# A change to a kernel

A Trainium2 kernel in raw Bass. Each change is traced through the code before it is run; then its result is given, and at the end why.

## The inputs

From the reference program:

~~~python
D_MODEL = 1024
BATCH = 1
SEQ = 1024
DEPTH = 2
N_MIXERS = 3
EPS = 1e-6
D_FF = 4 * D_MODEL
MLSTM_HEADS = 4
MLSTM_DV = D_MODEL // MLSTM_HEADS
MLSTM_DQK = MLSTM_DV // 2
MLSTM_CHUNK = 128
GATE_SOFTCAP = 15.0
MLSTM_QK = MLSTM_HEADS * MLSTM_DQK
MLSTM_IN = 2 * MLSTM_QK + 2 * D_MODEL + 2 * MLSTM_HEADS
DIFF_HEADS = 8
DIFF_DH = D_MODEL // (2 * DIFF_HEADS)
DIFF_DV = 2 * DIFF_DH
Q_BLOCK = 128
ROPE_THETA = 10000.0
SSD_INNER = 2 * D_MODEL
SSD_HEADDIM = 64
SSD_HEADS = SSD_INNER // SSD_HEADDIM
SSD_GROUPS = 8
SSD_STATE = 128
SSD_CONV = 4
SSD_CHUNK = 128
SSD_BC = SSD_GROUPS * SSD_STATE
SSD_CONV_DIM = SSD_INNER + 2 * SSD_BC
SSD_IN = SSD_INNER + SSD_CONV_DIM + SSD_HEADS
kernel_name = 'hybrid_mlstm_diffattn_ssd_trunk'
~~~

The reference program's inputs, by name, type and shape:

~~~text
x: float32 [1, 1024, 1024]
ln_mix: float32 [2, 1024]
ln_mlp: float32 [2, 1024]
w_up: float32 [2, 1024, 4096]
w_down: float32 [2, 4096, 1024]
ln_f: float32 [1024]
mlstm_w_in: float32 [1, 1024, 3080]
mlstm_b_gate: float32 [1, 8]
mlstm_norm: float32 [1, 1024]
mlstm_w_out: float32 [1, 1024, 1024]
diff_w_in: float32 [1, 1024, 3072]
diff_lam: float32 [1, 4, 64]
diff_norm: float32 [1, 128]
diff_w_out: float32 [1, 1024, 1024]
ssd_w_in: float32 [0, 1024, 6176]
ssd_conv_w: float32 [0, 4, 4096]
ssd_conv_b: float32 [0, 4096]
ssd_dt_bias: float32 [0, 32]
ssd_A_log: float32 [0, 32]
ssd_D: float32 [0, 32]
ssd_norm: float32 [0, 2048]
ssd_w_out: float32 [0, 2048, 1024]
~~~

## The kernel

This version passes the check below. Parts that the changes do not touch are left out, as marked.

~~~python
import math
import concourse.bass as bass
from concourse import mybir
from contextlib import ExitStack
import numpy as np
D = 1024
S = 1024
P = 128
NT = D // P
HALF = S // 2
NB = S // P
DFF = 4 * D
MH = 4
MV = D // MH
# ... lines 15 to 43 left out
        self.engine, self.sem, self.base, self.n = engine, sem, 0, 0
# ... lines 45 to 52 left out
class Feed:
    def __init__(self, do, total):
        self.do, self.total, self.at = do, total, 0
    def __call__(self, n):
        end = min(self.at + n, self.total)
        self.do(self.at, end)
        self.at = end
def trunk(nc, x, ln_mix, ln_mlp, w_up, w_down, ln_f, m_w_in, m_b, m_norm, m_w_out,
# ... lines 61 to 79 left out
    UNITS = 8
    STAGES = 7
# ... lines 82 to 86 left out
    def half_stage(layer, unit, s, q):
        return 2 * STAGES * UNITS * layer + 2 * stage_of(unit, s) + q + 1
    def read_at(layer, unit, q):
        return 2 * (UNITS * layer + unit) + q + 1
# ... lines 91 to 118 left out
    def norm_at(e, half=1):
        return e + 1 + sum(e > by_halves or (e == by_halves and half == 1) for by_halves in (2, 4))
# ... lines 121 to 131 left out
    with ExitStack() as ctx:
        def sem(name):
            return ctx.enter_context(nc.semaphore(name))
        def sb(name, shape, dt=f32, stack=ctx):
            return stack.enter_context(nc.sbuf_tensor(name, shape, dt))
# ... lines 137 to 141 left out
        acc = sb("acc", [P, 2, HALF])
# ... lines 143 to 146 left out
        ident = sb("ident", [P, P])
# ... lines 148 to 154 left out
        rstd = sb("rstd", [P, NB])
# ... lines 156 to 164 left out
        with ExitStack() as s:
            fout = sb("fout", [P, NT, D], stack=s)
# ... lines 167 to 210 left out
        a11 = sb("a11", [P, 4, HALF])
# ... lines 212 to 215 left out
        RAW = {"a11": a11, "a12u": a12u, "a12d": a12d, "a21": a21, "a22u": a22u, "a22d": a22d, "s": s_blk}
# ... lines 217 to 229 left out
        sc, gate_in, rows = sq, relu, flat(acc[:, :, :])
# ... lines 231 to 236 left out
        g_li, g_nb = hnf[0:MH, 0:S], hnf[0:MH, S:2 * S]
        g_m = m_cur[0:MH, 0]
        g_out = m_cur[:, 1]
        gain = gains[:, 0:5 * NT].rearrange("p (e t) -> p e t", t=NT)
        ROW = [0, 2, 1, 3, 4]
# ... lines 242 to 245 left out
        dps = ctx.enter_context(nc.psum_tensor("dps", [P, 2, HALF], f32))
        aps = ctx.enter_context(nc.psum_tensor("aps", [P, 4, HALF], f32))
        mps = ctx.enter_context(nc.psum_tensor("mps", [P, 2, HALF], f32))
        def x_bank(q):
            return aps[:, 2 * q:2 * q + 2]
# ... lines 251 to 257 stand in the diff
        gate_ld = sem("gate_ld")
        x_ld = [sem(f"x_ld{d}") for d in range(NT)]
        w_ld = [sem("w_ld0"), sem("w_ld1")]
        w_split = sem("w_split")
        first_hi = sem("first_hi")
# ... lines 263 to 265 left out
        act_ready = sem("act_ready")
        emit_hi = sem("emit_hi")
        hid_ready = sem("hid_ready")
        raw_ld = {n: sem(f"{n}_ld") for n in ("a11", "a12u", "a12d", "a21", "a22u", "a22d")}
# ... lines 270 to 274 left out
        hs_done = sem("hs_done")
        p1_read, p2_read, p5_read, u2_read = sem("p1_read"), sem("p2_read"), sem("p5_read"), sem("u2_read")
# ... lines 277 to 283 left out
        rstd_ready, bc_done = sem("rstd_ready"), sem("bc_done")
# ... lines 285 to 300 left out
        first_swapped, first_rot = [sem("first_q_swapped"), sem("first_k_swapped")], sem("first_rot")
        vt_done, vt_ready = sem("vt_done"), sem("vt_ready")
        s_done, max_ready, exp_done = sem("s_done"), sem("max_ready"), sem("exp_done")
        comb_ready, t_done, t_out = sem("comb_ready"), sem("t_done"), sem("t_out")
        pv_done, o_out = sem("pv_done"), sem("o_out")
# ... lines 306 to 312 stand in the diff
        def _(sp):
            def load_panel(g, slot, src):
                if g is not None:
                    sp.wait_ge(w_split, g - 2)
                sp.dma_start(w_raw[:, slot], src).then_inc(w_ld[slot], 16)
# ... lines 318 to 320 left out
            def load_x(start, end):
                for d in range(start, end):
# ... lines 323 to 329 left out
            gcol0 = 2 * MH * MQ + 2 * D
# ... lines 331 to 341 left out
            def swap_first(j, half):
                cut = slice(half * HALF, (half + 1) * HALF)
# ... lines 344 to 347 left out
            def load_tables():
                sp.wait_ge(hs_done, half_stage(0, UNITS - 1, 4, 1))
# ... lines 350 to 367 left out
            def mixer_loads(layer):
                def six(i, first=False):
                    g = G_MIX[layer] + 6 * i
                    for p in range(6):
# ... lines 372 to 400 left out
                        if first and p == (1 if layer == 0 else 5):
                            sp.wait_ge(act_ready, 32 * layer + 16)
# ... lines 403 to 448 left out
            def load_b(layer, c, s):
                g = stage_of(2 * c, s)
                sp.wait_ge(hs_done, half_stage(layer, 0, g - 3, 1))
# ... lines 452 to 454 left out
            def a11_free(layer, unit):
                sp.wait_ge(a_added, added_at(layer, unit, "s2", 1))
                sp.wait_ge(a_ready, half_stage(layer, unit, 0, 1))
            def mlp_loads(layer):
# ... lines 459 to 471 left out
                sp.wait_ge(act_ready, 16 * (2 * layer + 2))
# ... lines 473 to 478 left out
                sp.wait_ge(a_ready, half_stage(layer, 0, 4, 1))
# ... lines 480 to 482 left out
                for c in range(4):
                    up, down = 2 * c, 2 * c + 1
                    if c > 0:
                        sp.wait_ge(a_ready, half_stage(layer, up - 1, 5, 1))
                        load_a("a22d", down_block(layer, c, 2, 2))
                        sp.wait_ge(a_ready, half_stage(layer, up - 1, 6, 1))
# ... lines 489 to 495 left out
                        sp.wait_ge(a_ready, half_stage(layer, up, 4, 1))
                        load_a("a21", down_block(layer, c, 2, 1))
                        load_b(layer, c, 6)
                    if c < 3:
                        sp.wait_ge(a_ready, half_stage(layer, up, 6, 1))
                        load_a("a22u", up_block(layer, c + 1, 2, 2))
                        sp.wait_ge(a_added, added_at(layer, up, "s4", 1))
                        sp.wait_ge(a_ready, half_stage(layer, up, 1, 1))
# ... lines 504 to 506 left out
                        sp.wait_ge(a_ready, half_stage(layer, down, 3, 1))
# ... lines 508 to 511 left out
                sp.wait_ge(a_ready, half_stage(layer, 6, 1, 1))
# ... lines 513 to 517 left out
            for n in range(NB):
                for j in range(2):
                    sp.wait_ge(f_out[j], n + 1)
                sp.dma_start(out_v[:, n], fout[:, n]).then_inc(out_st, 16)
            sp.wait_ge(out_st, 16 * NB)
        @block.gpsimd
        def _(pool):
            nc.gpsimd.memset(w_raw[:, 0], 0.0).then_inc(const_ok, 1)
            nc.gpsimd.memset(ident[:, :], 0.0).then_inc(pool_chain, 1)
# ... lines 527 to 540 left out
            def split(g, slot, use, first=False, piece=NT, free=None, to=None):
                hi, lo = (w_hi[:, slot], w_lo[:, slot]) if to is None else to
                pool.wait_ge(w_ld[slot], 16 * use)
                if not first:
                    pool.wait_ge(half_done, 2 * (g - 1) if free is None else free)
# ... lines 546 to 556 left out
            for n in range(2, 2 * NT):
# ... lines 558 to 560 left out
                nc.gpsimd.tensor_tensor(acc[:, n % 2], acc[:, n % 2], sq[:, n % 2], ALU.add).then_inc(x_added, 1)
# ... lines 562 to 633 left out
            def a_sums(layer, unit):
# ... lines 635 to 639 left out
                for q in range(2):
                    pool.wait_ge(a_ready, half_stage(layer, unit - 1, 4 if up else 5, q))
                    nc.gpsimd.tensor_tensor(half_of(s_blk, q), half_of(a21, q), half_of(RAW[a22], q),
                                            ALU.add).then_inc(a_added, 1)
                pool.wait_ge(raw_ld["a11"], loaded_at(layer, unit))
# ... lines 645 to 647 left out
                for q in range(2):
                    pool.wait_ge(a_ready, half_stage(layer, unit, s1_at, q))
# ... lines 650 to 652 left out
                for q in range(2):
                    pool.wait_ge(a_ready, half_stage(layer, unit, s2_at, q))
# ... lines 655 to 688 left out
        def _(pe):
            def half_panel(g, slot, half, hi, lo, ready=None, base=0, hooks={}, order=range(NT), taken=None, weights=None):
# ... lines 691 to 693 left out
                pe.wait_ge(evac, 2 * g + half - 1 if taken is None else taken)
# ... lines 695 to 724 left out
            def sum_squares(e, to=mps):
                pe.wait_ge(act_ready, 16 * (e + 1))
# ... lines 727 to 730 left out
            def broadcast_rstd(e, to=aps):
                pe.wait_ge(rstd_ready, norm_at(e))
# ... lines 733 to 737 left out
            def broadcast_half(e, half):
                pe.wait_ge(rstd_ready, norm_at(e, half))
# ... lines 740 to 744 left out
            def first_half_sums(e):
                pe.wait_ge(act_ready, 16 * e + 8)
                pe.wait_ge(p4_read, read_at(e // 2 - 1, UNITS - 1, 1))
                sum_half(0, aps[:, 3:4]).then_inc(ss_done, 1)
            def second_half_sums(e):
                pe.wait_ge(act_ready, 16 * (e + 1))
                sum_half(1).then_inc(ss_done, 1)
            def first_panels(g, e):
                half_panel(g, g % 2, 0, *one, act_ready, 16 * e, order=HIGH_FIRST)
                half_panel(g, g % 2, 1, *one, act_ready, 16 * e, order=HIGH_FIRST,
                           hooks={1: lambda: broadcast_half(e, 0), 5: lambda: second_half_sums(e)})
                half_panel(g + 1, (g + 1) % 2, 0, *one, hooks={2: lambda: broadcast_half(e, 1)})
# ... lines 757 to 766 left out
            def bank_free(layer, unit, s, q):
                n = UNITS * layer + unit
                if unit % 2 == 0:
                    if s == 0 and unit > 0:
                        pe.wait_ge(p4_read, read_at(layer, unit - 1, q))
                    elif s == 1 and unit > 0:
                        pe.wait_ge(p2_read, read_at(layer, unit - 1, q))
                    elif s == 1 and q == 1:
                        pe.wait_ge(bc_read, layer + 1)
                    elif s == 2:
                        pe.wait_ge(p2_read, read_at(layer, unit, q))
                    elif s == 3:
                        pe.wait_ge(p1_read, read_at(layer, unit, q))
                    elif s == 4:
                        pe.wait_ge(u2_read, read_at(layer, unit, q))
                    elif s == 5:
                        pe.wait_ge(p5_read, read_at(layer, unit, q))
                    elif s == 6:
                        pe.wait_ge(u3_read, read_at(layer, unit, q))
                else:
                    if s == 0:
                        pe.wait_ge(p4_read, read_at(layer, unit - 1, q))
                    elif s == 1:
                        pe.wait_ge(p3_read, read_at(layer, unit - 1, q))
                    elif s == 2:
                        pe.wait_ge(p1_read, read_at(layer, unit, q))
                    elif s == 3:
                        pe.wait_ge(u2_read, read_at(layer, unit, q))
                    elif s == 4:
                        pe.wait_ge(p5_read, read_at(layer, unit, q))
                    elif s == 5:
# ... lines 798 to 804 stand in the diff
                to = (x_bank if (UP_OUT if up else DOWN_OUT)[s] == "x" else z_bank)(q)
                new = (UP_NEW if up else DOWN_NEW)[s]
                pe.wait_ge(a_ready, half_stage(layer, unit, s, q))
                bank_free(layer, unit, s, q)
                for n in range(2):
                    for k in range(4):
                        if q == n == 0 and k % 2 == 0:
                            if up and unit > 0:
                                if k == 0:
                                    pe.wait_ge(b_ld[g % 3], B_LOADS[layer, unit // 2, s])
                            else:
                                pe.wait_ge(b_ready, b_at(layer, unit, s, k // 2))
                        wh, wl = A_HI[slot][:, 2 * k + n], A_LO[slot][:, 2 * k + n]
                        nc.tensor.matmul(to[:, n], wh, ring[:, 0, k], start=new and k == 0, stop=False,
                                         skip_group_check=not new)
                        nc.tensor.matmul(to[:, n], wl, ring[:, 0, k], start=False, stop=False,
# ... lines 821 to 829 stand in the diff
                    if n == 1:
                        sum_squares(e, dps)
# ... lines 832 to 842 stand in the diff
                g, slot, (hi, lo) = G_OUT[layer], G_OUT[layer] % 2, y_parts(layer)
                rh, rl = piece(hi, k, half), piece(lo, k, half)
                nc.tensor.matmul(dps[:, half], w_hi[:, slot, k], rh, start=(k == 0), stop=False)
                nc.tensor.matmul(dps[:, half], w_lo[:, slot, k], rh, start=False, stop=False)
                return nc.tensor.matmul(dps[:, half], w_hi[:, slot, k], rl, start=False, stop=(k == NT - 1))
# ... lines 848 to 857 left out
            def second_tiles(layer, half, start, end):
# ... lines 859 to 862 left out
                for k in range(start, end):
# ... lines 864 to 867 left out
                if end == NT:
# ... lines 869 to 883 left out
            for s in range(NT + 2):
# ... lines 885 to 893 left out
                if s == 0:
                    pe.wait_ge(gain_ld, 16 * 5)
                    n_rows = 6 * NT + 1
                    nc.tensor.transpose(mps[:, 1, 0:n_rows], gain_rows,
                                        ident[0:n_rows, 0:n_rows]).then_inc(gain_done, 1)
                if s >= 2:
# ... lines 900 to 902 left out
                    for half in range(2):
                        pe.wait_ge(act_ready, 2 * d + half + 1)
# ... lines 905 to 1082 left out
            pe.wait_ge(p2_read, read_at(0, UNITS - 1, 0))
# ... lines 1084 to 1102 left out
            attention_start(0, first=True)
            attention_first(0, head_feed(0, 0), first=True)
# ... lines 1105 to 1108 left out
            def last_rows(half):
                pe.wait_ge(on_ready, AH + half)
                for n in range(4):
                    last = nc.tensor.transpose(aps[:, 1 + 2 * half, n * P:(n + 1) * P], o8[:, 4 * half + n], ident[:, :])
# ... lines 1113 to 1129 left out
            second_tiles(1, 0, 7, NT)
            second_tiles(1, 1, 1, 2)
            last_rows(1)
            second_tiles(1, 1, 2, 7)
            late_tiles(1, 1)
# ... lines 1135 to 1167 stand in the diff
        @block.scalar
        def _(act):
            for j in range(2):
                act.dma_start(gbias[32 * j:32 * j + MH, 0:1],
                              m_b[0, MH * j:MH * (j + 1)].rearrange("(p t) -> p t", t=1)).then_inc(const_ld, 16)
            act.dma_start(lam[:, :, :], a_lam[0].partition_broadcast(P)).then_inc(const_ld, 16)
            act.wait_ge(gain_ready, 1)
            def emit(e, d, half, n, ready, value):
                cut = slice(half * HALF, (half + 1) * HALF)
# ... lines 1177 to 1179 left out
                elif e > 0:
                    act.wait_ge(act_ready, n - 1)
                src = h[:, d, cut]
                last = nc.scalar.activation((acc if e == 0 and d == 0 else sq)[:, half], src, ACT.Square)
                if e == 0:
                    last = nc.scalar.activation(piece(one[0], d, half), src, ACT.Copy,
                                                scale=gain[:, ROW[e], d:d + 1])
                elif half == tokens(1):
                    last = nc.scalar.activation(b_ring[d // 4][:, 0, d % 4], src, ACT.Copy,
                                                scale=gain[:, ROW[e], d:d + 1])
                last.then_inc(emit_hi, 1)
            ch = Chain(act, act_chain)
            def split_y(layer, between=None):
                for half in range(2):
                    if half == 1 and between is not None:
# ... lines 1195 to 1199 left out
                    for t in range(EARLY[layer], NT):
                        cut = slice(half * HALF, (half + 1) * HALF)
                        nc.scalar.activation(piece(one[0], t, half), h[:, t, cut], ACT.Copy).then_inc(ysplit, 1)
# ... lines 1203 to 1211 left out
            def a_split(layer, unit, j):
# ... lines 1213 to 1224 left out
                elif name == "a11":
                    act.wait_ge(raw_ld["a11"], loaded_at(layer, unit))
                else:
                    act.wait_ge(raw_ld[name], loaded_at_own(layer, c))
                if a >= 3:
                    act.wait_ge(hs_done, half_stage(layer, 0, 0, 0) + a - 3)
                elif a >= 1:
                    act.wait_ge(half_done, 2 * (G_OUT[layer] + 6 + a))
                nc.scalar.activation(kt_view(A_HI[a % 3]), half_of(RAW[name], q), ACT.Copy).then_inc(a_hi, 1)
            def b_split(layer, unit, s, q):
                g = stage_of(unit, s)
                if g >= 3:
                    act.wait_ge(hs_done, half_stage(layer, 0, g - 3, 1))
# ... lines 1238 to 1240 left out
                if unit == 0:
# ... lines 1242 to 1246 left out
                    if s == 5:
                        for n in range(2):
                            d = 4 + 2 * q + n
                            last = nc.scalar.activation(to[:, n], h_block(2, 2, q)[:, n], ACT.Copy,
                                                        scale=gain[:, ROW[2 * layer + 1], d:d + 1])
# ... lines 1252 to 1268 left out
            def minuend(layer, q):
                for n in range(2):
                    d = 2 * q + n
                    last = nc.scalar.activation(a22d[:, d], h_block(1, 2, q)[:, n], ACT.Copy,
                                                scale=gain[:, ROW[2 * layer + 1], d:d + 1])
                last.then_inc(x12_ready, 1)
            def copy_out(layer, unit, s, q):
                act.wait_ge(hs_done, half_stage(layer, unit, s, q))
                if s == 0:
                    nc.scalar.activation(tiles_of(h11, q), x_bank(q), ACT.Copy).then_inc(p1_read, 1)
                elif s == 2:
                    nc.scalar.activation(tiles_of(h22, q), z_bank(q), ACT.Copy).then_inc(p5_read, 1)
                elif s == 3:
                    nc.scalar.activation(tiles_of(h12, q), x_bank(q), ACT.Copy).then_inc(u2_read, 1)
            def square(layer, c, block, q):
                if block < 3:
                    act.wait_ge(relu_ready, relu_at(layer, c, block, q))
                else:
                    act.wait_ge(p4_read, read_at(layer, 2 * c, q))
                t = tiles_of([h11, h22, h12, h21][block], q)
                nc.scalar.activation(t, t, ACT.Square).then_inc(h_ready, 1)
            def last_emit(layer, n):
# ... lines 1291 to 1295 left out
                act.wait_ge(read, read_at(layer, UNITS - 1, q))
                if n < 2:
                    act.wait_ge(a_added, added_at(layer, UNITS - 1, "s2", 1))
                else:
                    act.wait_ge(act_ready, 16 * e + n - 1)
# ... lines 1301 to 1303 left out
                else:
                    to = piece(one[0], d, half)
                    if n == 0:
                        act.wait_ge(a_ready, half_stage(layer, UNITS - 2, 6, 1))
                    elif n == 4:
                        act.wait_ge(b_ready, b_at(layer, UNITS - 1, 3, 1))
                    elif n == 8:
                        act.wait_ge(a_ready, half_stage(layer, UNITS - 1, 4, 1))
                    elif n == 12:
                        act.wait_ge(b_ready, b_at(layer, UNITS - 1, 6, 1))
                nc.scalar.activation(to, h[:, d, cut], ACT.Copy,
                                     scale=gain[:, ROW[e], d:d + 1]).then_inc(emit_hi, 1)
# ... lines 1316 to 1349 left out
            def down(layer, c):
                unit = 2 * c + 1
                for s in range(STAGES):
# ... lines 1353 to 1380 left out
            def first_high_part(n):
                g = G_MIX[1] + n
                act.wait_ge(w_ld[g % 2], 16 * ((g + 1) // 2))
                if n < 2:
                    act.wait_ge(hs_done, half_stage(0, UNITS - 1, 5, 1) + n)
                else:
                    act.wait_ge(half_done, 2 * (g - 1))
                nc.scalar.activation(w_hi[:, g % 2], w_raw[:, g % 2], ACT.Copy).then_inc(first_hi, 1)
            def last_emits(layer, s, q):
                at = {(4, 0): (0, 2), (4, 1): (2, 4), (5, 0): (4, 6), (5, 1): (6, 8), (6, 0): (8, 10),
                      (6, 1): (10, 16 if layer == 0 else 14)}.get((s, q), (0, 0))
# ... lines 1392 to 1407 stand in the diff
                    down(layer, c)
            for d in range(NT):
                for half in range(2):
                    emit(0, d, half, 2 * d + half, xt_copied, 2 * d + half + 1)
            act.wait_ge(z_ready, 3)
            ch.link(nc.scalar.activation(g_ti, g_z[0:MH], ACT.Tanh, scale=1.0 / CAP, bias=gbias[0:MH, 1:2]))
            ch.link(nc.scalar.activation(g_tf, g_z[32:32 + MH], ACT.Tanh, scale=1.0 / CAP,
                                         bias=gbias[32:32 + MH, 1:2]))
            ch.link(nc.scalar.activation(g_ex, g_tf, ACT.Exp, scale=-CAP))
            nc.scalar.activation(g_nlf, g_ex, ACT.Ln, bias=1.0)
            nc.scalar.activation(g_li, g_ti, ACT.Copy, scale=CAP).then_inc(gate_act, 1)
# ... lines 1419 to 1421 left out
            nc.scalar.activation(g_out[32:32 + MH], g_afloor, ACT.Exp, scale=2.0)
            nc.scalar.activation(g_out[64:64 + MH], g_akey, ACT.Exp)
            ch.link(nc.scalar.activation(rows[32:32 + MH], g_astate, ACT.Exp, scale=-1.0))
            nc.scalar.activation(rows_hl[32:32 + MH], rows[32:32 + MH], ACT.Copy)
            nc.scalar.activation(rows_hl[0:MH], g_m, ACT.Copy, scale=-1.0).then_inc(gate_act, 1)
            act.wait_ge(gates_ready, 1)
            def mlstm_core(hd):
# ... lines 1429 to 1432 left out
                for s in range(NB + 1):
                    if s < NB:
# ... lines 1435 to 1438 left out
                        if c < NB - 1:
                            nc.scalar.activation(kw[:, b], aps[:, b, 0:P], ACT.Copy, scale=cols[:, 2, c, ds(hd, 1)])
                        nc.scalar.activation(vt[:, b, 0:MV], aps[:, b, P:3 * P], ACT.Copy).then_inc(v_ready, 1)
# ... lines 1442 to 1445 left out
                    if s >= 1:
                        c, n, b = s - 1, 8 * hd + s - 1, (s - 1) % 2
                        act.wait_ge(n_done, n + 1)
                        nc.scalar.activation(hn[:, c], aps[:, 2 + b, 0:MV + 1], ACT.Copy)
                        nc.scalar.activation(flat(relu[:, :, :])[:, b * MV:(b + 1) * MV], aps[:, 2 + b, 0:MV], ACT.Square,
                                             scale=(0.5 / MV) ** 0.5, accum_out=small[:, 3, c:c + 1]).then_inc(num_out, 1)
            def mlstm_last():
# ... lines 1453 to 1462 left out
                for s in range(NB + 1):
                    if s < NB:
# ... lines 1465 to 1470 left out
                        nc.scalar.activation(vt[:, b, 0:MV], aps[:, b, P:3 * P], ACT.Copy).then_inc(v_ready, 1)
# ... lines 1472 to 1475 left out
                    if s >= 1:
# ... lines 1477 to 1479 left out
                        nc.scalar.activation(flat(relu[:, :, :])[:, b * MV:(b + 1) * MV], aps[:, 2 + b, 0:MV], ACT.Square,
                                             scale=(0.5 / MV) ** 0.5, accum_out=small[:, 3, c:c + 1]).then_inc(num_out, 1)
            def last_sigmoid():
                act.wait_ge(evac, 2 * G_OUT[0])
                nc.scalar.activation(mo[:, 1, HALF:S], mo[:, 1, HALF:S], ACT.Sigmoid).then_inc(sig_ready, 1)
# ... lines 1485 to 1490 left out
            act.wait_ge(hs_done, half_stage(0, UNITS - 1, 6, 1))
            act.wait_ge(act_ready, 16 * 3)
            first_high_part(2)
            first_high_part(3)
            def split_q(hd, c):
                if c == 0:
                    act.wait_ge(rot_ready, 2 * hd + 1)
                nc.scalar.activation(q_hi[MAP[c], c], a_next[MAP[c], 0], ACT.Copy).then_inc(qk_hi, 1)
            def split_k(hd):
                act.wait_ge(rot_ready, 2 * hd + 2)
                for c in range(2):
                    nc.scalar.activation(k_st[MAP[c], c], a_next[MAP[c], 1], ACT.Copy).then_inc(qk_hi, 1)
# ... lines 1503 to 1518 left out
            def step(hd, s, more=False, follows=True):
                m, n = s - 1, 8 * hd + s - 1
                for t in range(BATCHES[m]):
# ... lines 1522 to 1526 left out
                    nc.scalar.activation(at[:, 3 * t:3 * t + k],
                                         mps[:, u % 2, 0:k * P].rearrange("p (n d) -> p n d", d=P),
                                         ACT.Copy).then_inc(t_out, 1)
# ... lines 1530 to 1538 left out
                nc.scalar.activation(o8[:, m], mps[:, 0, 3 * P:4 * P], ACT.Copy,
                                     scale=small[:, 11, m:m + 1])
                nc.scalar.activation(acc[:, m % 2, 0:P], mps[:, 0, 3 * P:4 * P], ACT.Square,
                                     scale=small[:, 11, m:m + 1],
# ... lines 1543 to 1553 left out
            split_k(0)
            attention_start(0)
            step(0, 1, follows=False)
            with act.Fori(0, AH - 1) as hd:
                attention_core(hd, True)
            attention_core(AH - 1, False)
# ... lines 1560 to 1571 stand in the diff
            def emit(e, d, half, n):
                cut = slice(half * HALF, (half + 1) * HALF)
                dve.wait_ge(emit_hi, n + 1)
                if e == 0:
                    nc.vector.scalar_tensor_tensor(piece(one[1], d, half), h[:, d, cut], gain[:, ROW[e], d:d + 1],
                                                   piece(one[0], d, half).bitcast(f32), ALU.mult,
                                                   ALU.subtract).then_inc(act_ready, 1)
                    return
                nc.vector.tensor_tensor(acc[:, half], acc[:, half], sq[:, half], ALU.add).then_inc(act_ready, 1)
                if half == tokens(1):
                    ring = b_ring[d // 4]
                    nc.vector.scalar_tensor_tensor(ring[:, 1, d % 4], h[:, d, cut], gain[:, ROW[e], d:d + 1],
                                                   ring[:, 0, d % 4].bitcast(f32), ALU.mult,
                                                   ALU.subtract).then_inc(b_ready, 1)
            def rsqrt_seed(v, y):
                ch.link(nc.vector.tensor_scalar(y.bitcast(i32), v.bitcast(i32), -0.5,
                                                float(0x5F3759DF - 0x400000 - 0x80000000), ALU.mult, ALU.add))
            def rsqrt_step(v, y, t):
                ch.link(nc.vector.tensor_tensor(t, v, y, ALU.mult))
                ch.link(nc.vector.tensor_tensor(t, t, y, ALU.mult))
                return nc.vector.scalar_tensor_tensor(y, t, -1.5, y, ALU.add, ALU.mult)
# ... lines 1593 to 1599 left out
            def norm(e, sums=mps):
                dve.wait_ge(ss_done, norm_at(e))
                v, t = scratch(sums[:, 0], 2 * NB)
                ch.link(nc.vector.tensor_scalar(v, sums[:, 0, 0:NB], 0.5 / D, 0.5 * EPS, ALU.mult, ALU.add))
                rsqrt_of_twice(v, rstd[:, :], t).then_inc(rstd_ready, 1)
# ... lines 1605 to 1608 left out
            def norm_half(e, half, sums):
                cut = slice(4 * half, 4 * half + 4)
                dve.wait_ge(ss_done, norm_at(e, half))
                v, t = scratch(sums[:, 0], 2 * NB, 4)
                ch.link(nc.vector.tensor_scalar(v, sums[:, 0, cut], 0.5 / D, 0.5 * EPS, ALU.mult, ALU.add))
                rsqrt_of_twice(v, rstd[:, cut], t).then_inc(rstd_ready, 1)
            def copy_rstd(e, half):
                dve.wait_ge(bc_done, norm_at(e, half))
# ... lines 1617 to 1621 left out
            def add_h(g, d, half, done=None, bank=None):
                cut = slice(half * HALF, (half + 1) * HALF)
                dve.wait_ge(half_done, 2 * g + half + 1 if done is None else done)
                nc.vector.tensor_tensor(h[:, d, cut], h[:, d, cut], dps[:, half] if bank is None else bank,
                                        ALU.add).then_inc(evac, 1)
# ... lines 1627 to 1659 left out
            def a_rest(layer, unit, j):
# ... lines 1661 to 1666 left out
                dve.wait_ge(a_hi, half_stage(layer, unit, s, q))
# ... lines 1668 to 1719 left out
            def early_sum(layer, unit, which, q):
# ... lines 1721 to 1723 left out
                if which == "s1":
                    dve.wait_ge(raw_ld["a21"], loaded_at(layer, unit))
                    dve.wait_ge(raw_ld[a22], loaded_at_own(layer, unit // 2))
                    if unit == 1:
                        dve.wait_ge(a_ready, half_stage(layer, 0, 5, q))
                    last = nc.vector.tensor_tensor(half_of(s_blk, q), half_of(a21, q), half_of(RAW[a22], q), ALU.add)
                elif which == "s3":
                    dve.wait_ge(raw_ld["a11"], loaded_at(layer, unit))
                    dve.wait_ge(a_added, added_at(layer, unit, "s1", q))
                    last = nc.vector.tensor_tensor(half_of(a21, q), half_of(a11, q), half_of(a21, q), ALU.subtract)
                elif which == "s2":
                    dve.wait_ge(a_ready, half_stage(layer, unit, s1_at, q))
                    last = nc.vector.tensor_tensor(half_of(s_blk, q), half_of(s_blk, q), half_of(a11, q), ALU.subtract)
                else:
                    dve.wait_ge(raw_ld[a12], loaded_at_own(layer, unit // 2))
                    dve.wait_ge(a_ready, half_stage(layer, unit, s2_at, q))
# ... lines 1740 to 1745 left out
            def up_add(layer, unit, s, q):
                dve.wait_ge(hs_done, half_stage(layer, unit, s, q))
                n = read_at(layer, unit, q)
                if s == 1:
                    dve.wait_ge(p1_read, n)
                    t = tiles_of(h11, q)
                    nc.vector.tensor_tensor(t, t, z_bank(q), ALU.add).then_inc(p2_read, 1)
                elif s == 4:
                    dve.wait_ge(p5_read, n)
                    t = tiles_of(h22, q)
                    nc.vector.tensor_tensor(t, t, x_bank(q), ALU.add).then_inc(u3_read, 1)
                elif s == 5:
                    dve.wait_ge(u2_read, n)
                    t = tiles_of(h12, q)
                    nc.vector.tensor_tensor(t, t, z_bank(q), ALU.add).then_inc(p3_read, 1)
# ... lines 1761 to 1765 left out
            def up_relu(layer, unit, s, q):
                n = read_at(layer, unit, q)
                if s == 1:
                    dve.wait_ge(p2_read, n)
# ... lines 1770 to 1778 left out
            def down_add(layer, unit, s, q):
                dve.wait_ge(hs_done, half_stage(layer, unit, s, q))
# ... lines 1781 to 1784 left out
                nc.vector.tensor_tensor(to, to, src, ALU.add).then_inc(read, 1)
# ... lines 1786 to 1788 left out
            def mlp_rstd(layer):
                dve.wait_ge(bc_done, norm_at(2 * layer + 1))
                ch.link(nc.vector.tensor_copy(rstd_bc[:, :, :], mps[:, 0:2]))
                nc.vector.memset(acc[:, :, :], 0.0).then_inc(bc_read, 1)
# ... lines 1793 to 1902 left out
            def last_emit(layer, n):
# ... lines 1904 to 1910 left out
                add = nc.vector.tensor_tensor(acc[:, half], acc[:, half], a11[:, n % 2], ALU.add)
# ... lines 1912 to 1986 left out
            for c in range(NB):
# ... lines 1988 to 1992 left out
                end = slice((c + 1) * P - 1, (c + 1) * P)
# ... lines 1994 to 2121 left out
            def mlstm_last():
# ... lines 2123 to 2127 left out
                for s in range(NB):
# ... lines 2129 to 2139 left out
                    if s >= 1:
                        c, n, b = s - 1, 8 * hd + s - 1, (s - 1) % 2
                        dve.wait_ge(n_done, n + 1)
                        if c == 0:
                            nc.vector.tensor_copy(st[:, 1], mps[:, 0, 0:MV + 1]).then_inc(st_ready, 1)
                        else:
                            dve.wait_ge(st_ready, (NB - 1) * hd + c)
                            nc.vector.scalar_tensor_tensor(st[:, 1 - b], st[:, b],
                                                           sc[:, c // 4, (c % 4 + 1) * P - 1:(c % 4 + 1) * P],
                                                           mps[:, 0, 0:MV + 1], ALU.mult,
                                                           ALU.add).then_inc(st_ready, 1)
# ... lines 2151 to 2207 left out
            def combine(hd, m):
# ... lines 2209 to 2214 left out
                nc.vector.scalar_tensor_tensor(ee[:, 0, 0:w], ee[:, 1, 0:w], small[:, 1, m:m + 1],
                                               ee[:, 0, 0:w], ALU.mult, ALU.add).then_inc(comb_ready, 1)
# ... lines 2217 to 2285 left out
            def last_root(half):
                cut = slice(4 * half, 4 * half + 4)
                v, t = scratch(aps[:, 1 + 2 * half], 0, 4)
                return v, small[:, 2, cut], t
            def last_root_start(half):
                v, y, t = last_root(half)
                dve.wait_ge(o_out, 8 * (AH - 1) + 4 * half + 4)
                ch.link(nc.vector.tensor_scalar(v, small[:, 3, 4 * half:4 * half + 4], 0.5 / (D // AH), 0.5 * EPS,
                                                ALU.mult, ALU.add))
# ... lines 2295 to 2317 left out
            dve.wait_ge(first_reloaded, 16 * sum(IN_RING))
            add_h(G_OUT[1], 0, 0)
            last_out(1)
            ch.link(nc.vector.memset(acc[:, :, :], 0.0))
            dve.wait_ge(oy_out, 2 * AH)
# ... lines 2323 to 2340 stand in the diff
def kernel(**inputs):
    import concourse.bacc as _bacc
    from concourse.bass_utils import run_bass_kernel_spmd as _run
    nc = _bacc.Bacc("TRN2", target_bir_lowering=False, num_devices=1)
    arrays, args = {}, []
# ... lines 2346 to 2350 left out
    args.append(nc.dram_tensor("out", (1, S, D), mybir.dt.float32, kind="ExternalOutput").ap())
    trunk(nc, *args)
    return _run(nc, [arrays], core_ids=[0]).results[0]["out"]
~~~

## The check

Each version is built for the chip and then run in the instruction-level simulator with its race detector on. The run must end, and the outputs must be finite and agree with the reference within bounds. A version can fail by a data race, a semaphore race, a deadlock, NaN or inf, wrong values, a read of memory that it has not written, or a refusal by the build. The simulator fills memory that was never written with NaN and refuses most reads of bytes that still belong to an earlier tile. The race detector takes semaphore waits and drains, with what follows from them, as order. Queue order serves between TensorE's matmuls and transposes, except in the row-tile case below; on another engine it does not order a compute instruction's write after an earlier compute instruction's read, whatever the distance. It also counts as data races, when nothing orders them, two engines on one PSUM bank and 32-partition quadrant, reads included; two matmuls from different row tiles of one tiling mode into one bank and quadrant; and two Pool instructions in which different Q7 cores both read or both write the same 16 partitions, the cores being counted from each operand's start partition. A wait on an engine's compute instruction covers its earlier compute instructions. Most reads of SBUF or PSUM bytes last written under another tensor's name are refused, padding included.

## Change 1, to the kernel above

~~~diff
--- before.py
+++ after.py
@@ -251,7 +251,7 @@
         def z_bank(q):
             return (dps if q == 0 else mps)[:, 0:2]
         def out_bank(n, j):
-            return [aps[:, 2 * j], dps[:, j], mps[:, j]][n % 3]
+            return [aps[:, 2 * j], dps[:, j], mps[:, j]][n % 2 if n < 4 else (n - 2) % 3]
         gain_ld, const_ld, cs_ld = sem("gain_ld"), sem("const_ld"), sem("cs_ld")
         gain_done, gain_ready = sem("gain_done"), sem("gain_ready")
         gate_split, z_ready = sem("gate_split"), sem("z_ready")
@@ -306,7 +306,8 @@
         on_ready = sem("on_ready")
         oy_done, oy_out = sem("oy_done"), sem("oy_out")
         ft_done, out_st = sem("ft_done"), sem("out_st")
-        f_out = [sem("f_out_dve"), sem("f_out_act")]
+        f_out = [sem("f_out_first"), sem("f_out_second")]
+        last_piece = sem("last_piece")
         last_add, last_square = sem("last_add"), sem("last_square")
         block = ctx.enter_context(nc.Block())
         @block.sync
@@ -798,7 +799,7 @@
                         pe.wait_ge(u3_read, read_at(layer, unit, q))
                     elif s == 6:
                         pe.wait_ge(p3_read, read_at(layer, unit, q))
-            def half_product(layer, unit, s, q, hook=None):
+            def half_product(layer, unit, s, q, hook=None, first=None):
                 up = unit % 2 == 0
                 g = stage_of(unit, s)
                 slot, ring = (2 * g + q) % 3, b_ring[g % 3]
@@ -821,9 +822,21 @@
                                          skip_group_check=not new)
                         last = nc.tensor.matmul(to[:, n], wh, ring[:, 1, k], start=False, stop=(k == 3),
                                                 skip_group_check=not new)
+                    if first is not None and n == 0:
+                        last.then_inc(first, 1)
                     if hook:
                         hook(n)
                 last.then_inc(hs_done, 1)
+            def out_block(n):
+                for j in range(2):
+                    if n in (2, 3):
+                        pe.wait_ge(f_out[j], n - 1)
+                    elif n > 4:
+                        pe.wait_ge(f_out[j], n - 2)
+                    for d in range(4):
+                        last = nc.tensor.transpose(out_bank(n, j)[:, d * P:(d + 1) * P],
+                                                   h[:, 4 * j + d, n * P:(n + 1) * P], ident[:, :])
+                    last.then_inc(ft_done, 1)
             def mlp(layer):
                 e = 2 * layer + 1
                 def norm_hook(n):
@@ -832,11 +845,21 @@
                 def next_hook(n):
                     if n == 1 - layer:
                         first_half_sums(2 * layer + 2)
-                hooks = {(0, 0, 0): norm_hook, (UNITS - 1, STAGES - 1, 0): next_hook}
+                    elif layer == 1:
+                        pe.wait_ge(rstd_ready, norm_at(4, 0))
+                        pe.wait_ge(emit_hi, 16 * 4 + 8)
+                        out_block(0)
+                def last_hook(n):
+                    if layer == 1 and n == 0:
+                        pe.wait_ge(p2_read, read_at(1, UNITS - 1, 0))
+                        out_block(1)
+                hooks = {(0, 0, 0): norm_hook, (UNITS - 1, STAGES - 1, 0): next_hook,
+                         (UNITS - 1, STAGES - 1, 1): last_hook}
                 for unit in range(UNITS):
                     for s in range(STAGES):
                         for q in range(2):
-                            half_product(layer, unit, s, q, hooks.get((unit, s, q)))
+                            end = (layer, unit, s, q) == (1, UNITS - 1, STAGES - 1, 1)
+                            half_product(layer, unit, s, q, hooks.get((unit, s, q)), last_piece if end else None)
                         if unit == s == 0:
                             broadcast_rstd(e, mps)
             def out_tile(layer, half, k):
@@ -1135,33 +1158,19 @@
             second_tiles(1, 1, 7, NT)
             other_panels(1)
             mlp(1)
-            def out_block(n):
-                for j in range(2):
-                    if n >= 3:
-                        pe.wait_ge(f_out[j], n - 2)
-                    for d in range(4):
-                        last = nc.tensor.transpose(out_bank(n, j)[:, d * P:(d + 1) * P],
-                                                   h[:, 4 * j + d, n * P:(n + 1) * P], ident[:, :])
-                    last.then_inc(ft_done, 1)
             def last_sums(squares, first=False):
                 for j in range(4):
                     last = nc.tensor.matmul(aps[:, 1, 4 + j:5 + j], squares[:, j * P:(j + 1) * P], ones[:, 0:1],
                                             start=(first and j == 0), stop=True,
                                             skip_group_check=not (first and j == 0))
                 return last
-            pe.wait_ge(act_ready, 16 * 4 + 14)
+            out_block(2)
+            pe.wait_ge(act_ready, 16 * 4 + 15)
             last_sums(acc[:, 1], first=True)
-            pe.wait_ge(rstd_ready, norm_at(4, 0))
-            out_block(0)
-            pe.wait_ge(last_square, 1)
-            last_sums(a11[:, 0])
             pe.wait_ge(last_square, 2)
             last_sums(a11[:, 1]).then_inc(ss_done, 1)
-            pe.wait_ge(p2_read, read_at(1, UNITS - 1, 0))
-            out_block(1)
+            out_block(3)
             pe.wait_ge(last_add, 2)
-            out_block(2)
-            out_block(3)
             pe.wait_ge(emit_hi, 16 * 5)
             for n in range(4, NB):
                 out_block(n)
@@ -1392,16 +1401,24 @@
                 for n in range(*at):
                     if layer == 0 and n == 14:
                         first_high_part(1)
+                    if layer == 1 and n == 12:
+                        out_half(0, 0)
+                        out_half(0, 1)
                     last_emit(layer, n)
-            def last_pair():
-                cut = slice(HALF, S)
-                for n in range(2):
-                    act.wait_ge(last_add, n + 1)
-                    act.wait_ge(act_ready, 16 * 4 + 13 + n)
-                    nc.scalar.activation(a11[:, n], h[:, 2 + n, cut], ACT.Square).then_inc(last_square, 1)
-                for n in range(2):
-                    nc.scalar.activation(h[:, 2 + n, cut], h[:, 2 + n, cut], ACT.Copy,
-                                         scale=gain[:, ROW[4], 2 + n:3 + n]).then_inc(emit_hi, 1)
+            def out_half(n, j):
+                act.wait_ge(rstd_ready, norm_at(4, n // 4))
+                act.wait_ge(ft_done, 2 * n + j + 1)
+                if n > 0 and j == 0:
+                    act.wait_ge(f_out[0], n)
+                nc.scalar.activation(fout[:, n, j * HALF:(j + 1) * HALF], out_bank(n, j), ACT.Copy,
+                                     scale=rstd[:, n:n + 1]).then_inc(f_out[j], 1)
+            def last_square_of(n):
+                act.wait_ge(last_add, n + 1)
+                act.wait_ge(act_ready, 16 * 4 + 13 + n)
+                nc.scalar.activation(a11[:, n], h[:, 2 + n, HALF:S], ACT.Square).then_inc(last_square, 1)
+            def last_scale_of(n):
+                nc.scalar.activation(h[:, 2 + n, HALF:S], h[:, 2 + n, HALF:S], ACT.Copy,
+                                     scale=gain[:, ROW[4], 2 + n:3 + n]).then_inc(emit_hi, 1)
             def mlp(layer):
                 for c in range(4):
                     up(layer, c)
@@ -1560,12 +1577,16 @@
             split_y(1)
             emissions(3, G_OUT[1])
             mlp(1)
-            last_pair()
-            for n in range(NB):
-                act.wait_ge(rstd_ready, norm_at(4, n // 4))
-                act.wait_ge(ft_done, 2 * n + 2)
-                nc.scalar.activation(fout[:, n, HALF:D], out_bank(n, 1), ACT.Copy,
-                                     scale=rstd[:, n:n + 1]).then_inc(f_out[1], 1)
+            out_half(1, 1)
+            last_square_of(0)
+            last_scale_of(0)
+            last_square_of(1)
+            out_half(2, 1)
+            last_scale_of(1)
+            out_half(3, 0)
+            out_half(3, 1)
+            for n in range(4, NB):
+                out_half(n, 1)
         @block.vector
         def _(dve):
             ch = Chain(dve, dve_chain)
@@ -2323,18 +2344,28 @@
             split_y(1, (1,))
             out_product(1)
             mlp(1)
-            dve.wait_ge(hs_done, half_stage(1, UNITS - 1, 6, 1))
-            for n in range(2):
+            def last_piece_add(n):
+                if n == 0:
+                    dve.wait_ge(last_piece, 1)
+                else:
+                    dve.wait_ge(hs_done, half_stage(1, UNITS - 1, 6, 1))
                 nc.vector.tensor_tensor(h[:, 2 + n, HALF:S], h[:, 2 + n, HALF:S], z_bank(1)[:, n],
                                         ALU.add).then_inc(last_add, 1)
             def out_half(n):
                 dve.wait_ge(rstd_ready, norm_at(4, n // 4))
+                dve.wait_ge(f_out[0], n)
                 dve.wait_ge(ft_done, 2 * n + 1)
                 nc.vector.tensor_scalar(fout[:, n, 0:HALF], out_bank(n, 0), rstd[:, n:n + 1], None,
                                         ALU.mult).then_inc(f_out[0], 1)
-            out_half(0)
+            last_piece_add(0)
+            out_half(1)
+            dve.wait_ge(last_square, 1)
+            dve.wait_ge(act_ready, 16 * 4 + 14)
+            nc.vector.tensor_tensor(acc[:, 1], acc[:, 1], a11[:, 0], ALU.add).then_inc(act_ready, 1)
+            last_piece_add(1)
+            out_half(2)
             norm_half(4, 1, aps[:, 1:2])
-            for n in range(1, NB):
+            for n in range(4, NB):
                 out_half(n)
 _INS = ["x", "ln_mix", "ln_mlp", "w_up", "w_down", "ln_f", "mlstm_w_in", "mlstm_b_gate", "mlstm_norm",
         "mlstm_w_out", "diff_w_in", "diff_lam", "diff_norm", "diff_w_out"]
~~~

### Trace

1. The hunks, in order.
- `out_bank`: blocks 0–3 alternate `aps[:, 2*j]` and `dps[:, j]`; from 4 on, `(n - 2) % 3`.
- Semaphores: `f_out` renamed, `last_piece` added.
- `half_product`: optional `first` increment on the last matmul of n = 0.
- `out_block` moves above PE `mlp`, with new `f_out` waits; hooks issue blocks 0 and 1 around half products (7,6,0) and (7,6,1) of layer 1.
- PE tail: block 2, sums of `acc[:, 1]` and `a11[:, 1]`, block 3, then blocks 4–7.
- ACT: `out_half(n, j)` on `fout`; block 0 before `last_emit` 12; `last_pair` divided.
- ACT tail: an explicit interleaving.
- DVE tail: piecewise adds, a new `acc[:, 1]` add, halves 1, 2 and 4–7.

2. Banks by block. n=0: aps 0/2; 1: dps 0/1; 2: aps 0/2; 3: dps 0/1; 4: (4-2)%3=2, mps; 5: aps; 6: dps; 7: mps. Reuse waits: block 2 needs `f_out[j]` ≥ 1 (block 0 out), block 3 ≥ 2. Block 5 needs ≥ 3 (block 2), block 6 ≥ 4 (block 3), block 7 ≥ 5 (block 4). Block 4 has no `f_out` wait, but mps was last read by the DVE adds, and `pe.wait_ge(last_add, 2)` stands before the loop. Every reuse is covered.

3. Can `f_out[0]` be met by a different increment, now that two engines raise it? ACT raises it to 1 for block 0. DVE block 1 waits ≥ 1 and gives 2; DVE block 2 waits ≥ 2 and gives 3. ACT `out_half(3, 0)` has `act.wait_ge(f_out[0], n)` with n=3 and gives 4; DVE 4 waits ≥ 4. The increments form one chain. `f_out[1]` belongs to ACT alone, in the order 0,1,2,3,4–7. SP waits n+1 on both, so each row's two halves are in before its DMA.

4. First use of aps by block 0, now inside (7,6,0). Are the x banks empty? In `next_hook`, n=0 runs `first_half_sums(4)`, which waits `p4_read` for (7, q=1), hence also q=0. The next up unit's s=0, an x-bank stage by `copy_out`, waits on that same semaphore, so p4 is the final x read. The sums use aps 3; block 0 uses aps 0 and 2. `norm_half(4, 0)`'s operands are left out, but the sums it needs are in bank 3. No shared bank shows.

5. Block 0's data: tokens 0–127 of all eight d. `pe.wait_ge(emit_hi, 16 * 4 + 8)` is 72, the first eight emissions of e=4. `first_half_sums` takes the same eight as the first token half. Blocks 1–3 also stay below token 512. Blocks 4–7 follow emit_hi 80, whose last two counts come from `last_scale_of`.

6. Block 1 goes into dps between n=0 and n=1 of (7,6,1). The (7,6,0) result was in dps; `pe.wait_ge(p2_read, read_at(1, UNITS - 1, 0))` stands first. Product (7,6,1) writes mps, so the transposes touch neither of its banks, and its n=0 sum already closed with `stop=(k == 3)`. The `first_mm` rule of the Trainium skill's PSUM page (bits cleared per bank) therefore hurts nothing.

7. `last_piece`: raised by the last n=0 matmul of (7,6,1). DVE then reads `z_bank(1)[:, 0]`, mps 0, while PE fills mps 1. These are distinct 2 KiB banks. Piece 1 waits hs_done (7,6,1). The increments sit on producing matmuls, and MATMULs complete in program order (the Trainium skill's TensorE page), so the value means what is needed.

8. `act_ready`: DVE emissions 0–13 leave 64+14=78. `last_square_of(0)` waits 77, so emission 12's read of `a11[:, 0]` is over; `last_square_of(1)` waits 78 for emission 13's `a11[:, 1]`. DVE waits `last_square` 1 and act_ready 78, then adds `a11[:, 0]` into `acc[:, 1]` and raises 79. PE's new wait is 16*4+15=79. Its sum has `start` at j=0; the second, after `last_square` 2, accumulates with no start in aps 1. Block 2 is issued before both sums and nothing on PE stands between them, so those bits survive. The dropped sum over `a11[:, 0]` is replaced by the DVE add.

9. In-place scaling: `last_square_of(0)` reads `h[:, 2, HALF:S]` and `last_scale_of(0)` writes it next, on ACT, with no wait. Is that an unordered write after a read? The scale is itself an in-place reader of those bytes. The old `last_pair` ended squares and scales the same way: square of n=1, then scales with no wait, and that version was accepted. The change tightens n=0 to that adjacency and loosens n=1, adding no new kind of access. This closes only by that evidence, so some doubt remains.

10. Deadlock, walked by engine. PE (7,6,0) tail needs emit_hi 72 and rstd_ready `norm_at(4,0)` = 4+1+1 = 6. Emissions 0–7 lie in ACT slots up to (5,1); the n=0 hook already needed them. The norm needs the sums issued in that n=0 hook. ACT before emission 12 waits ft_done 1 and 2, and rstd 6.
The suspicion: if DVE ran `norm_half(4, 0)` after its own emission 12, DVE would wait emit_hi 77 while ACT waited rstd 6. The place of that call is left out; nothing printed puts it so late.

11. Remaining chain. PE hook 1: p2_read, then block 1 (ft_done 4). DVE: piece 0, half 1 (f_out[0] 1, ft_done 3). ACT: `out_half(1, 1)`, square 0 after last_add 1. DVE: act_ready 79, piece 1 (hs_done, with no PE wait behind it except p2_read), half 2 after ft_done 5. ACT: square 1, `out_half(2, 1)` after ft_done 6; PE block 2 needed only f_out ≥ 1. PE: 79, `last_square` 2, ss_done, block 3 (f_out ≥ 2 on both). ACT: scale 1, then half 3 with f_out[0] 3 from DVE. DVE: `norm_half(4, 1)` to rstd 7, then 4–7. No cycle appears.

12. `fout` comes from the inner ExitStack, so its bytes may be shared with later buffers. Rows 0 and 1 are now written while (7,6,1) still reads its operands: g=55, A slot 111%3=0, ring 55%3=1. Previously hs_done (7,6,1) came first. The allocation lines are left out, so an overlap with ring 1 or slot 0 can neither be shown nor excluded. Rows 2 and up follow ft_done of block 2, which is issued after all those matmuls.

13. Definitions and legality: `out_half` and `out_block` are defined before `mlp(1)` runs; layer 0 passes through both hooks without new work. ACT reading PSUM with a [P,1] scale and DVE `tensor_scalar` from PSUM keep the old operand forms. Transposes still go to PSUM in fp32.

14. Weighing: every printed bank reuse, count and semaphore closes. The riskiest new access is the early ACT write of `fout[:, 0]` from aps; its PSUM side closes with `act.wait_ge(ft_done, 2 * n + j + 1)`. What stays open is the storage under `fout` (a race) and the place of `norm_half(4, 0)` (a deadlock), both in lines left out. No printed line shows either fault, so the forecast is a pass with reserve.

Verdict before the run: it passes the check (chance of passing: 70 in 100).

### Result

The version passed the check. It also gave the right result on a Trainium2 chip.

## Why change 1 passed

A near version failed with a semaphore race:

~~~text
SemaphoreRace: Activation (I-13660) increments semaphore 220:f_out_first from 3 to 4 and is not ordered after SP (I-667)'s wait for it >= 3, which can be met by DVE (I-16956) (incremented it to 3) and also by this update: on hardware the wait may pass after either.
~~~

From that version to this one:

~~~diff
--- before.py
+++ after.py
@@ -1409,4 +1409,6 @@
                 act.wait_ge(rstd_ready, norm_at(4, n // 4))
                 act.wait_ge(ft_done, 2 * n + j + 1)
+                if n > 0 and j == 0:
+                    act.wait_ge(f_out[0], n)
                 nc.scalar.activation(fout[:, n, j * HALF:(j + 1) * HALF], out_bank(n, j), ACT.Copy,
                                      scale=rstd[:, n:n + 1]).then_inc(f_out[j], 1)
~~~

The easiest place to break is the shared counter `f_out[0]`. The old code let DVE alone raise it; now ACT raises it for rows 0 and 3 and DVE for rows 1, 2 and 4 to 7. SP sends row n after `sp.wait_ge(f_out[j], n + 1)`, so a count is meaningful only if increments come in row order.

Rows 2 and 3 lie on different engines. PE block 3 needs `f_out[j]` at only 2, so ACT can reach `out_half(3, 0)` before DVE finishes `out_half(2)`. The line `act.wait_ge(f_out[0], n)`, with n = 3, stops it there until DVE's increment to 3. DVE's own `dve.wait_ge(f_out[0], n)` orders the other handovers.

The near version lacks exactly the ACT wait. Its message names ACT's increment from 3 to 4, and SP's wait for 3 that either ACT or DVE could meet. If ACT came first, SP could send row 2 before DVE wrote its first half. That order on a chip was not run.

The deciding rule, one wait met by only one possible increment, comes from the message; the check's text only names a semaphore race among the failures. With the wait, ACT's update need not follow SP's wait; it follows DVE's, so it cannot stand in for it.

The trace in hindsight. The forecast was right. Step 3 decided it: it asked whether two engines' increments could be confused and quoted the line the near version lacks.

Step 9 is false in "tightens n=0 to that adjacency and loosens n=1". In the old `last_pair` one ACT instruction stood between each square and its scale. Now n=0 has none, and n=1 still has one, `out_half(2, 1)`.

Steps 10 and 12 rested on left-out lines, the place of `norm_half(4, 0)` and the storage under `fout`; step 9 rested on the earlier acceptance. The run settles all three for the simulator: no deadlock, no race. The chip run shows only a right result.

To carry over. When increments of one counted semaphore are divided between engines and consumers wait for the single counts, check that each increment is ordered after the preceding one, as by a wait for the preceding count, or after the consumers' waits for that count, so that every consumer's wait can be met by one increment only.
